# Expert-stage row gathers run five experts ahead over four rotating input buffers

A Trainium2 kernel in raw Bass, reviewed for correctness before it was run.

## The reference

~~~python
import jax, jax.numpy as jnp
from jax import lax
import numpy as np
D_MODEL = 1024
BATCH = 1
SEQ = 1024
DEPTH = 1
DEC_BATCH = 8
DEC_SEQ = 1
PAST_LEN = 8192
PAGE_SIZE = 128
HEAD_DIM = 64
N_Q_HEADS = 8
N_KV_HEADS = 2
Q_PER_KV = N_Q_HEADS // N_KV_HEADS
ATTN_WIDTH = N_Q_HEADS * HEAD_DIM
KV_WIDTH = N_KV_HEADS * HEAD_DIM
WINDOW = 128
ROPE_THETA = 10000.0
GMLP_WIDTH = D_MODEL - ATTN_WIDTH
GMLP_GROUPS = 8
GMLP_GROUP_DIM = GMLP_WIDTH // GMLP_GROUPS
CHUNK = 128
MIX_WIDTH = ATTN_WIDTH + GMLP_WIDTH
Q_END = ATTN_WIDTH
K_END = Q_END + KV_WIDTH
V_END = K_END + KV_WIDTH
U_END = V_END + GMLP_WIDTH
IN_PROJ_WIDTH = U_END + GMLP_WIDTH
N_GROUPS = 4
EXPERTS_PER_GROUP = 8
N_EXPERTS = N_GROUPS * EXPERTS_PER_GROUP
TOP_K = 2
D_EXPERT = 256
EPS = 1e-6
NEG_INF = -1e30
kernel_name = "hymba_swa_sink_gmlp_hier_moe_step"
def rmsnorm(x, g):
    xf = x.astype(jnp.float32)
    y = xf * lax.rsqrt(jnp.mean(xf * xf, axis=-1, keepdims=True) + EPS)
    return (y * g.astype(jnp.float32)).astype(x.dtype)
def layernorm(x, g, b):
    xf = x.astype(jnp.float32)
    mu = jnp.mean(xf, axis=-1, keepdims=True)
    xc = xf - mu
    y = xc * lax.rsqrt(jnp.mean(xc * xc, axis=-1, keepdims=True) + EPS)
    return (y * g.astype(jnp.float32) + b.astype(jnp.float32)).astype(x.dtype)
def rope(x, pos):
    half = HEAD_DIM // 2
    inv_freq = ROPE_THETA ** (-jnp.arange(half, dtype=jnp.float32) * 2.0 / HEAD_DIM)
    ang = pos.astype(jnp.float32)[:, None] * inv_freq[None, :]
    cos = jnp.cos(ang)[:, None, :]
    sin = jnp.sin(ang)[:, None, :]
    xf = x.astype(jnp.float32)
    x1, x2 = xf[..., :half], xf[..., half:]
    return jnp.concatenate([x1 * cos - x2 * sin, x2 * cos + x1 * sin], axis=-1).astype(x.dtype)
def sink_softmax(scores, mask, sinks_kg):
    s = jnp.where(mask, scores, NEG_INF)
    sink = jnp.broadcast_to(sinks_kg.astype(jnp.float32)[:, :, None, None], s.shape[:-1] + (1,))
    p = jax.nn.softmax(jnp.concatenate([s, sink], axis=-1), axis=-1)
    return p[..., :-1]
def mix_inputs(x, norm_g, w_in):
    b, s = x.shape[:2]
    z = rmsnorm(x, norm_g) @ w_in
    q = z[..., :Q_END].reshape(b, s, N_Q_HEADS, HEAD_DIM)
    k = z[..., Q_END:K_END].reshape(b, s, N_KV_HEADS, HEAD_DIM)
    v = z[..., K_END:V_END].reshape(b, s, N_KV_HEADS, HEAD_DIM)
    u = jax.nn.gelu(z[..., V_END:U_END], approximate=False)
    vg = jax.nn.gelu(z[..., U_END:], approximate=False)
    return q, k, v, u, vg
def swa_prompt(q, k, v, sinks):
    b, s = q.shape[:2]
    nb = s // WINDOW
    qb = q.reshape(b, nb, WINDOW, N_KV_HEADS, Q_PER_KV, HEAD_DIM)
    kb = k.reshape(b, nb, WINDOW, N_KV_HEADS, HEAD_DIM)
    vb = v.reshape(b, nb, WINDOW, N_KV_HEADS, HEAD_DIM)
    pad = ((0, 0), (1, 0), (0, 0), (0, 0), (0, 0))
    kk = jnp.concatenate([jnp.pad(kb, pad)[:, :-1], kb], axis=2)
    vv = jnp.concatenate([jnp.pad(vb, pad)[:, :-1], vb], axis=2)
    scores = jnp.einsum('bnqkgd,bnskd->bnkgqs', qb, kk,
                        preferred_element_type=jnp.float32) * (HEAD_DIM ** -0.5)
    blk = jnp.arange(nb, dtype=jnp.int32)[:, None, None] * WINDOW
    qpos = blk + jnp.arange(WINDOW, dtype=jnp.int32)[None, :, None]
    kpos = blk - WINDOW + jnp.arange(2 * WINDOW, dtype=jnp.int32)[None, None, :]
    diff = qpos - kpos
    mask = (diff >= 0) & (diff <= WINDOW) & (kpos >= 0)
    p = sink_softmax(scores, mask[None, :, None, None], sinks.reshape(N_KV_HEADS, Q_PER_KV))
    o = jnp.einsum('bnkgqs,bnskd->bnqkgd', p.astype(vv.dtype), vv)
    return o.reshape(b, s, ATTN_WIDTH)
def swa_sample(q, k_new, v_new, k_cache, v_cache, sinks):
    db, s = q.shape[:2]
    kk = jnp.concatenate([k_cache, k_new], axis=1)
    vv = jnp.concatenate([v_cache, v_new], axis=1)
    qg = q.reshape(db, s, N_KV_HEADS, Q_PER_KV, HEAD_DIM)
    scores = jnp.einsum('bqkgd,bskd->bkgqs', qg, kk,
                        preferred_element_type=jnp.float32) * (HEAD_DIM ** -0.5)
    qpos = WINDOW + jnp.arange(s, dtype=jnp.int32)[:, None]
    kpos = jnp.arange(kk.shape[1], dtype=jnp.int32)[None, :]
    diff = qpos - kpos
    mask = (diff >= 0) & (diff <= WINDOW)
    p = sink_softmax(scores, mask[None, None, None], sinks.reshape(N_KV_HEADS, Q_PER_KV))
    o = jnp.einsum('bkgqs,bskd->bqkgd', p.astype(vv.dtype), vv)
    return o.reshape(db, s, ATTN_WIDTH)
def causal_spatial(w_s):
    tril = jnp.tril(jnp.ones((CHUNK, CHUNK), dtype=bool))
    return jnp.where(tril[None], w_s, jnp.zeros_like(w_s))
def gmlp_prompt(u, vn, w_s, b_s):
    b, s = u.shape[:2]
    vc = vn.reshape(b, s // CHUNK, CHUNK, GMLP_GROUPS, GMLP_GROUP_DIM)
    sp = jnp.einsum('gts,bnsgd->bntgd', causal_spatial(w_s), vc) + b_s.T[None, None, :, :, None]
    return u * sp.reshape(b, s, GMLP_WIDTH)
def gmlp_sample(u, vn, w_s, b_s):
    db, s = u.shape[:2]
    vc = vn.reshape(db, s, GMLP_GROUPS, GMLP_GROUP_DIM)
    wm = causal_spatial(w_s)[:, :s, :s]
    sp = jnp.einsum('gts,bsgd->btgd', wm, vc) + b_s[:, :s].T[None, :, :, None]
    return u * sp.reshape(db, s, GMLP_WIDTH)
def hier_moe(h, w_rg, b_rg, w_re, b_re, w_gate, w_up, w_down):
    shape = h.shape
    t = h.reshape(-1, D_MODEL)
    n = t.shape[0]
    g_logits = jnp.einsum('td,dg->tg', t, w_rg, preferred_element_type=jnp.float32) + b_rg.astype(jnp.float32)
    g_prob = jax.nn.softmax(g_logits, axis=-1)
    g_idx = jnp.argmax(g_logits, axis=-1)
    g_w = jnp.take_along_axis(g_prob, g_idx[:, None], axis=-1)
    e_logits = jnp.einsum('td,dge->tge', t, w_re, preferred_element_type=jnp.float32) + b_re.astype(jnp.float32)
    e_sel = jnp.take_along_axis(e_logits, g_idx[:, None, None], axis=1)[:, 0]
    e_prob = jax.nn.softmax(e_sel, axis=-1)
    top_w, top_i = lax.top_k(e_prob, TOP_K)
    top_w = top_w / jnp.sum(top_w, axis=-1, keepdims=True)
    within = jnp.sum(jax.nn.one_hot(top_i, EXPERTS_PER_GROUP, dtype=jnp.float32) * top_w[..., None], axis=1)
    combine = (jax.nn.one_hot(g_idx, N_GROUPS, dtype=jnp.float32)[:, :, None]
               * within[:, None, :] * g_w[:, :, None]).reshape(n, N_EXPERTS)
    y = jnp.zeros((n, D_MODEL), jnp.float32)
    for e in range(N_EXPERTS):
        hid = jax.nn.silu(t @ w_gate[e]) * (t @ w_up[e])
        y = y + combine[:, e:e + 1] * (hid @ w_down[e]).astype(jnp.float32)
    return y.astype(h.dtype).reshape(shape)
def setup_inputs(seed: int = 0) -> dict:
    key = jax.random.key(seed)
    ks = jax.random.split(key, 24)
    f32 = jnp.float32
    nrm = lambda k, shp, sc: jax.random.normal(k, shp, f32) * sc
    return {
        "x_prompt": nrm(ks[0], (BATCH, SEQ, D_MODEL), 1.0),
        "x_sample": nrm(ks[1], (DEC_BATCH, DEC_SEQ, D_MODEL), 1.0),
        "cache_swa_k": nrm(ks[2], (DEPTH, DEC_BATCH, WINDOW, N_KV_HEADS, HEAD_DIM), 1.0),
        "cache_swa_v": nrm(ks[3], (DEPTH, DEC_BATCH, WINDOW, N_KV_HEADS, HEAD_DIM), 1.0),
        "norm_mix_g": 1.0 + nrm(ks[4], (DEPTH, D_MODEL), 0.02),
        "w_in": nrm(ks[5], (DEPTH, D_MODEL, IN_PROJ_WIDTH), D_MODEL ** -0.5),
        "attn_sinks": nrm(ks[6], (DEPTH, N_Q_HEADS), 0.5),
        "gmlp_ln_g": 1.0 + nrm(ks[7], (DEPTH, GMLP_WIDTH), 0.02),
        "gmlp_ln_b": nrm(ks[8], (DEPTH, GMLP_WIDTH), 0.02),
        "gmlp_w_s": nrm(ks[9], (DEPTH, GMLP_GROUPS, CHUNK, CHUNK), CHUNK ** -0.5),
        "gmlp_b_s": 1.0 + nrm(ks[10], (DEPTH, GMLP_GROUPS, CHUNK), 0.1),
        "w_out": nrm(ks[11], (DEPTH, MIX_WIDTH, D_MODEL), MIX_WIDTH ** -0.5),
        "norm_ffn_g": 1.0 + nrm(ks[12], (DEPTH, D_MODEL), 0.02),
        "router_group_w": nrm(ks[13], (DEPTH, D_MODEL, N_GROUPS), D_MODEL ** -0.5),
        "router_group_b": nrm(ks[14], (DEPTH, N_GROUPS), 0.01),
        "router_expert_w": nrm(ks[15], (DEPTH, D_MODEL, N_GROUPS, EXPERTS_PER_GROUP), D_MODEL ** -0.5),
        "router_expert_b": nrm(ks[16], (DEPTH, N_GROUPS, EXPERTS_PER_GROUP), 0.01),
        "expert_w_gate": nrm(ks[17], (DEPTH, N_EXPERTS, D_MODEL, D_EXPERT), D_MODEL ** -0.5),
        "expert_w_up": nrm(ks[18], (DEPTH, N_EXPERTS, D_MODEL, D_EXPERT), D_MODEL ** -0.5),
        "expert_w_down": nrm(ks[19], (DEPTH, N_EXPERTS, D_EXPERT, D_MODEL), D_EXPERT ** -0.5),
        "final_norm_g": 1.0 + nrm(ks[20], (D_MODEL,), 0.02),
    }
def reference(x_prompt, x_sample, cache_swa_k, cache_swa_v, norm_mix_g, w_in, attn_sinks,
              gmlp_ln_g, gmlp_ln_b, gmlp_w_s, gmlp_b_s, w_out, norm_ffn_g,
              router_group_w, router_group_b, router_expert_w, router_expert_b,
              expert_w_gate, expert_w_up, expert_w_down, final_norm_g):
    xp, xs = x_prompt, x_sample
    s_p = xp.shape[1]
    s_s = xs.shape[1]
    pos_p = jnp.arange(s_p, dtype=jnp.int32)
    pos_s = PAST_LEN + jnp.arange(s_s, dtype=jnp.int32)
    kp_l, vp_l, ks_l, vs_l, gs_l = [], [], [], [], []
    for l in range(DEPTH):
        moe_args = (router_group_w[l], router_group_b[l], router_expert_w[l], router_expert_b[l],
                    expert_w_gate[l], expert_w_up[l], expert_w_down[l])
        q, k, v, u, vg = mix_inputs(xp, norm_mix_g[l], w_in[l])
        q = rope(q, pos_p)
        k = rope(k, pos_p)
        att = swa_prompt(q, k, v, attn_sinks[l])
        vn = layernorm(vg, gmlp_ln_g[l], gmlp_ln_b[l])
        gm = gmlp_prompt(u, vn, gmlp_w_s[l], gmlp_b_s[l])
        xp = xp + jnp.concatenate([att, gm], axis=-1) @ w_out[l]
        xp = xp + hier_moe(rmsnorm(xp, norm_ffn_g[l]), *moe_args)
        kp_l.append(k[:, s_p - WINDOW:])
        vp_l.append(v[:, s_p - WINDOW:])
        q, k, v, u, vg = mix_inputs(xs, norm_mix_g[l], w_in[l])
        q = rope(q, pos_s)
        k = rope(k, pos_s)
        att = swa_sample(q, k, v, cache_swa_k[l], cache_swa_v[l], attn_sinks[l])
        vn = layernorm(vg, gmlp_ln_g[l], gmlp_ln_b[l])
        gm = gmlp_sample(u, vn, gmlp_w_s[l], gmlp_b_s[l])
        xs = xs + jnp.concatenate([att, gm], axis=-1) @ w_out[l]
        xs = xs + hier_moe(rmsnorm(xs, norm_ffn_g[l]), *moe_args)
        ks_l.append(k)
        vs_l.append(v)
        gs_l.append(vn)
    y_prompt = rmsnorm(xp, final_norm_g)
    y_sample = rmsnorm(xs, final_norm_g)
    new_k_prompt = jnp.stack(kp_l, axis=0)
    new_v_prompt = jnp.stack(vp_l, axis=0)
    new_k_sample = jnp.stack(ks_l, axis=0)
    new_v_sample = jnp.stack(vs_l, axis=0)
    new_gmlp_v_sample = jnp.stack(gs_l, axis=0)
    return (y_prompt, y_sample, new_k_prompt, new_v_prompt, new_k_sample, new_v_sample, new_gmlp_v_sample)
_drawn_inputs = setup_inputs
def setup_inputs(seed=0):
    import zlib
    import numpy as np
    out = dict(_drawn_inputs(seed))
    spreads = {}
    factors = {'attn_sinks': 8.0,
     'gmlp_ln_g': 7.819,
     'gmlp_ln_b': 8.267,
     'router_group_b': 12.631,
     'router_expert_b': 3.974,
     'final_norm_g': 8.738,
     'norm_ffn_g': 2.668}
    for name, (base, spread) in spreads.items():
        noise = np.random.default_rng([zlib.crc32(name.encode()), seed]).standard_normal(out[name].shape)
        drawn = base * np.exp(spread * noise) if base else spread * noise
        out[name] = __import__('jax').numpy.asarray(drawn.astype(out[name].dtype))
    for name, factor in factors.items():
        out[name] = (out[name] * factor).astype(out[name].dtype)
    return out
~~~

## The kernel before

This version passed the check below.

Parts that the change does not touch are left out, as marked.

~~~python
from contextlib import ExitStack
import concourse.bass as bass
from concourse import mybir
F32 = mybir.dt.float32
F32R = mybir.dt.float32r
BF16 = mybir.dt.bfloat16
I32 = mybir.dt.int32
U32 = mybir.dt.uint32
ALU = mybir.AluOpType
ACT = mybir.ActivationFunctionType
AX = mybir.AxisListType.X
P = 128
D = 1024
DC = D // P
N_PROMPT = 1024
N_SAMPLE = 8
N_TOK = N_PROMPT + N_SAMPLE
T_P = N_PROMPT // P
T = T_P + 1
HD = 64
NQ = 8
NKV = 2
QPK = NQ // NKV
ATT = NQ * HD
GW = 512
NG = 8
Z_COLS = 1792
WIN = 128
NGRP = 4
EPG = 8
NE = 32
FE = 256
EPS = 1e-6
SCALE = HD ** -0.5
NEG = -1e30
SLOTS = 128
PAST = 8192
OV_LINKS = 5
N_CHUNK = -(-N_TOK // SLOTS)
OOB = 100000.0
Z_GROUPS = [(0, 512), (512, 256), (768, 512), (1280, 512)]
WI_COLS = [(0, 768), (768, 1792)]
N_WI = 2 * DC // 2
N_WO = 4
WO_STAGED = 2
C_ID = 0
C_MF = C_ID + P
C_MR = C_MF + 2 * P
C_IO = C_MR + 2 * P
C_TR = C_IO + P
C_PR = C_TR + P
C_SEL = C_PR + 1
C_INV = C_SEL + N_SAMPLE
C_TILE = C_INV + T
C_CS = C_TILE + T
C_END = C_CS + T * HD
# ... lines 57 to 75 left out
def build(nc, x_rows, cache_k, cache_v, mix_g, w_in, sinks_b, sink_rows, ln_g, ln_b, w_s, b_sT, b_s, w_out, ffn_g,
          w_rg, b_r, w_re, w_gate, w_up, w_down, fin_g, consts,
          y_rows, k_prompt, v_prompt, k_sample, v_sample, g_sample):
    mix_d = nc.dram_tensor("mix_d", [T * P, D], F32).ap()
    h_d = nc.dram_tensor("h_d", [T * P, D], F32).ap()
    y_d = nc.dram_tensor("y_d", [2 * T * P, D], F32).ap()
    ctx = ExitStack()
    with ctx:
        def bank(name, n=1):
            return ctx.enter_context(nc.psum_tensor(name, [P, n * 512], F32))
        def sem(name):
            return ctx.enter_context(nc.semaphore(name))
        psT = [bank("psT0"), bank("psT1")]
        psZ = [bank("psZ0"), bank("psZ1")]
        psS = bank("psS", 2)
        psO = bank("psO")
        psG = bank("psG")
        base = 16512
        r1 = Region(nc, base, 0, 114688)
        r2 = Region(nc, base, 114688, 147456)
        r3 = Region(nc, base, 147456, 212800)
        cst = r3.take("cst", [P, C_END], F32)
        w_of = r3.take("w_of", [P, 2, T], F32)
        small = r3.take("small", [P, 64], F32)
        wi_hi = r1.take("wi_hi", [P, DC, Z_COLS], F32R)
        wi_lo = r1.take("wi_lo", [P, DC, Z_COLS], F32R)
        wi_raw = Region(nc, base, r1.at - 4 * DC * Z_COLS, r1.at).take("wi_raw", [P, DC, Z_COLS], F32)
        wo_stage = [r2.take(f"wo_stage{n}", [P, 2 * D], F32) for n in range(WO_STAGED)]
        x_t = r2.take("x_t", [P, D], F32)
        q_ro = r2.take("q_ro", [P, ATT], F32)
        qT = r2.take("qT", [P, QPK, P], F32)
        a1 = r3.at
        mix_t = r3.take("mix_t", [P, D], F32)
        xT_hi = r3.take("xT_hi", [P, DC, P], F32R)
        xT_lo = r3.take("xT_lo", [P, DC, P], F32R)
        k_ro = r3.take("k_ro", [P, P], F32)
        kT = r3.take("kT", [P, 2 * P], F32)
        v_t = r3.take("v_t", [P, 2, P], F32)
        v_new = r3.take("v_new", [P, P], F32)
        u_t = r3.take("u_t", [P, GW], F32)
        vg_t = r3.take("vg_t", [P, GW], F32)
        vn_t = r3.take("vn_t", [P, GW], F32)
        s_at = r3.at
        s_t = [r3.take(f"s_t{g}", [P, QPK, 2 * P], F32) for g in range(2)]
        s_end = r3.at
        r_tmp = Region(nc, base, s_at, s_end)
        ws_raw = r_tmp.take("ws_raw", [P, NG, P], F32)
        kc_t = r_tmp.take("kc_t", [P, N_SAMPLE, P], F32)
        pT = r3.take("pT", [P, 2 * QPK, P], F32)
        lng = r3.take("lng", [P, GW], F32)
        lnb = r3.take("lnb", [P, GW], F32)
        wsT = r3.take("wsT", [P, NG, P], F32)
        rope_a = r3.take("rope_a", [P, ATT], F32)
        rope_b = r3.take("rope_b", [P, ATT], F32)
        junk = r3.take("junk", [P, D], BF16)
        kcT = r3.take("kcT", [P, N_SAMPLE, P], F32)
        csr = r3.take("csr", [P, HD], F32)
        sink_t = r3.take("sink_t", [P, NQ], F32)
        bsT = r3.take("bsT", [P, NG], F32)
        gmix = r3.take("gmix", [P, DC], F32)
        st = r3.take("st", [P, 64], F32)
        sinkr = r3.take("sinkr", [P, 1], F32)
        w00 = r3.take("w00", [P, NG], F32)
        b00 = r3.take("b00", [P, NG], F32)
        r_s = Region(nc, base, r2.at, 147456)
        vc_t = r_s.take("vc_t", [P, N_SAMPLE, P], F32)
        sT_s = r_s.take("sT_s", [P, NKV, 32], F32)
        prod = r_s.take("prod", [P, 64], F32)
        s_s = r_s.take("s_s", [64, 132], F32)
        pT_s = r_s.take("pT_s", [P, 64], F32)
        selp = r_s.take("selp", [64, N_SAMPLE], F32)
        d_s = r_s.take("d_s", [N_SAMPLE, 64], F32)
        oT_s = r_s.take("oT_s", [P, N_SAMPLE, QPK], F32)
        q1 = Region(nc, base, 0, 114688)
        wo_hi = q1.take("wo_hi", [P, DC, D], F32R)
        wo_lo = q1.take("wo_lo", [P, DC, D], F32R)
        wo_in = Region(nc, base, q1.at - 4 * DC * D, q1.at).take("wo_in", [P, DC, D], F32)
        x1a = Region(nc, base, 114688, 147456).take("x1a", [P, T_P, D], F32)
        s2 = Region(nc, base, a1, 212800)
        x1b = s2.take("x1b", [P, D], F32)
        at4 = s2.at
        m_t = [s2.take(f"m_t{b}", [P, D], F32) for b in range(2)]
        h_t = s2.take("h_t", [P, D], F32)
        hT = s2.take("hT", [P, DC, P], F32)
        at4_end = s2.at = s_at
        mT_hi = [s2.take(f"mT_hi{b}", [P, DC, P], F32R) for b in range(2)]
        mT_lo = [s2.take(f"mT_lo{b}", [P, DC, P], F32R) for b in range(2)]
        at3, at3_end = s_at, s2.at
        ffg = s2.take("ffg", [P, D], F32)
        junk2 = s2.take("junk2", [P, D], BF16)
        w_r = s2.take("w_r", [P, DC, NGRP + NE], F32)
        b_rt = s2.take("b_rt", [P, NGRP + NE], F32)
        logits = s2.take("logits", [P, T, NGRP + NE], F32)
        s3 = Region(nc, base, s2.at, 212800)
        idx_src = s3.take("idx_src", [P, NE], I32)
        idx_dst = s3.take("idx_dst", [P, NE], I32)
        rk = s3.take("rk", [P, 2, T], F32)
        rhs_t = s3.take("rhs_t", [P, 2, T, 3 * NE], BF16)
        s3b = Region(nc, base, at3, at3_end)
        one_e = s3b.take("one_e", [P, 2, T, NE], F32)
        m_bf = s3b.take("m_bf", [P, T, NE], BF16)
        rank_s = s3b.take("rank_s", [P, T, NE], F32)
        tmp_e = s3b.take("tmp_e", [P, T, NE], F32)
        g8 = [s3b.take(f"g8_{n}", [P, T, EPG], F32) for n in range(6)]
        c9 = [s3b.take(f"c9_{n}", [P, T], F32) for n in range(12)]
        oh_r = s3b.take("oh_r", [P, 2, T, P], BF16)
        tr_bf = s3b.take("tr_bf", [P, P], BF16)
        on_bf = s3b.take("on_bf", [P, P], BF16)
        tab = s3b.take("tab", [P, 3 * NE], F32)
        tab2 = s3b.take("tab2", [P, 3, NE], F32)
        cnt_i = s3b.take("cnt_i", [P, 1], I32)
        wg = []
        wd = []
        wd_lo = []
        wd_hi = Region(nc, base, 57344, 65536).take("wd_hi", [P, 2, D], F32R)
        for n, at in enumerate([65536, 90112, 0, 24576]):
            e = Region(nc, base, at, at + 24576)
            wg.append(e.take(f"wg{n}", [P, 2, DC, FE], F32))
            wd.append(e.take(f"wd{n}", [P, 2, D], F32))
            wd_lo.append(Region(nc, base, e.at - 8 * D, e.at).take(f"wd_lo{n}", [P, 2, D], F32R))
        s4 = Region(nc, base, at4, at4_end)
        xg = [s4.take(f"xg{b}", [P, D], F32) for b in range(2)]
        xg += [Region(nc, base, at, at + 4 * D).take(f"xg{2 + n}", [P, D], F32) for n, at in enumerate([49152, 53248])]
        y_t = [s4.take(f"y_t{b}", [P, D], F32) for b in range(2)]
        y_t += [s3.take(f"y_t{b}", [P, D], F32) for b in (2, 3)]
        sg = s4.take("sg", [P, FE], F32)
        s4b = Region(nc, base, s3b.at, at3_end)
        hid = s4b.take("hid", [P, FE], F32)
        hidT_hi = s4b.take("hidT_hi", [P, 2, P], F32R)
        ic_src = s4b.take("ic_src", [P, 4], I32)
        ic_dst = s4b.take("ic_dst", [P, 4], I32)
        s4c = Region(nc, base, at3_end, at3_end + 4 * D + 2 * D)
        xgT = s4c.take("xgT", [P, DC, P], F32)
        hidT_lo = s4c.take("hidT_lo", [P, 2, P], F32R)
        hidT = Region(nc, base, s4c.at - 4 * 2 * P, s4c.at).take("hidT", [P, 2, P], F32)
        s6 = Region(nc, base, at4, at4 + 8 * D)
        fing = s6.take("fing", [P, D], F32)
        junk3 = s6.take("junk3", [P, D], BF16)
        fst = s6.take("fst", [P, 2, 4], F32)
        s6y = Region(nc, base, 0, 57344)
        yy = [s6y.take(f"yy{b}", [P, 2, D], F32) for b in range(4)]
        ident = cst[:, C_ID:C_ID + P]
        def x1(t):
            if isinstance(t, int) and t == T_P:
                return x1b[:]
            return x1a[:, t, :] if isinstance(t, int) else x1a[:, bass.ds(t, 1), :].squeeze(1)
        def rows(ap, t, n=P):
            return ap[t * P:t * P + n, :] if isinstance(t, int) else ap[bass.ds(t * P, n), :]
        s_settled = sem("s_settled")
        s_cst = sem("s_cst")
        s_small = sem("s_small")
        s_gmix = sem("s_gmix")
        s_ws = sem("s_ws")
        s_kc = sem("s_kc")
        s_vc = sem("s_vc")
        s_wi = [sem(f"s_wi{n}") for n in range(N_WI)]
        s_wo = [sem(f"s_wo{n}") for n in range(N_WO)]
        s_x = sem("s_x")
        s_whi = sem("s_whi")
        s_wlo = sem("s_wlo")
        s_zero = sem("s_zero")
        s_wmask = sem("s_wmask")
        s_tset = sem("s_tset")
        s_eset_a = sem("s_eset_a")
        s_eset_v = sem("s_eset_v")
        s_sq = sem("s_sq")
        s_rstd = sem("s_rstd")
        s_xTp = sem("s_xTp")
        s_xh = sem("s_xh")
        s_xl = sem("s_xl")
        s_z = sem("s_z")
        s_csr = sem("s_csr")
        s_qr = sem("s_qr")
        s_kr = sem("s_kr")
        s_qkTp = sem("s_qkTp")
        s_qT = sem("s_qT")
        s_kT = sem("s_kT")
        s_v = sem("s_v")
# ... lines 254 to 1064 left out
        def _(dve):
# ... lines 1066 to 1095 left out
            def rope(src, n, dst):
# ... lines 1097 to 1103 left out
                tt(dst[0], a[:, :, 0, :], b[:, :, 1, :], ALU.subtract)
                return tt(dst[1], a[:, :, 1, :], b[:, :, 0, :], ALU.add)
            def rope_q(t):
                dve.wait_ge(s_rstd, t + 1)
# ... lines 1108 to 1125 left out
            def softmax(t, g):
# ... lines 1127 to 1133 left out
                stt(out=s_t[g][:], in0=psS[:].rearrange("p (c s) -> p c s", c=QPK), scalar=SCALE, in1=mask,
                    op0=ALU.mult, op1=ALU.add).then_inc(s_sm, 1)
                dve.wait_ge(s_sm, 2 * t + g + 1)
                mx = st[:, 44 + 4 * g:48 + 4 * g]
# ... lines 1138 to 1149 left out
            def att_out(t, g):
                dve.wait_ge(s_p, 2 * t + g + 1)
                r = st[:, 52 + 4 * g:56 + 4 * g]
                step(tt(r, st[:, 16 + 4 * g:20 + 4 * g], st[:, 32 + 4 * g:36 + 4 * g], ALU.add))
                step(nc.vector.reciprocal(r, r))
                dve.wait_ge(s_pv, 2 * t + g + 1)
# ... lines 1156 to 1159 left out
            def gm_out(t):
# ... lines 1161 to 1165 left out
                step(tt(half.rearrange("p (g d) -> p g d", g=NG), psG[:].rearrange("p (g d) -> p g d", g=NG),
                        bsT[:].unsqueeze(2).to_broadcast([P, NG, HD]), ALU.add))
                tt(half, half, u_t[:], ALU.mult).then_inc(s_gmo, 1)
            def norm_v(t):
# ... lines 1170 to 1177 left out
                dve.wait_ge(s_lnr, t + 1)
                stt(out=vn_t[:], in0=vn_t[:], scalar=st[:, 6:7], in1=lnb[:], op0=ALU.mult, op1=ALU.add).then_inc(s_vn, 1)
            def k_out(t):
                dve.wait_ge(s_qkTp, 2 * t + 2)
# ... lines 1182 to 1243 left out
            def sample_gmlp():
# ... lines 1245 to 1250 left out
                step(tt(m3, v3, w00[0:N_SAMPLE, :].unsqueeze(2).to_broadcast([N_SAMPLE, NG, HD]), ALU.mult))
                step(tt(m3, m3, b00[0:N_SAMPLE, :].unsqueeze(2).to_broadcast([N_SAMPLE, NG, HD]), ALU.add))
                step(tt(mix_t[0:N_SAMPLE, ATT:D], mix_t[0:N_SAMPLE, ATT:D], u_t[0:N_SAMPLE, :], ALU.mult))
            def sample_maxima():
# ... lines 1255 to 1262 left out
            def sample_weights():
                dve.wait_ge(s_sa, 1)
                step(tt(st[0:64, 45:46], st[0:64, 42:43], st[0:64, 43:44], ALU.add))
                step(nc.vector.reciprocal(st[0:64, 45:46], st[0:64, 45:46]))
                ts(s_s[:, 0:P + 1], s_s[:, 0:P + 1], st[0:64, 45:46], None, ALU.mult).then_inc(s_sv, 1)
# ... lines 1268 to 1295 left out
            def residual(t, b, h):
# ... lines 1297 to 1299 left out
                part = x1(t)[:, h * 512:(h + 1) * 512]
                tt(part, part, psZ[h][:], ALU.add).then_inc(s_x1, 1)
            def h_rows(t):
                dve.wait_ge(s_r2, t + 1)
# ... lines 1304 to 1315 left out
            def logits_out(t):
                dve.wait_ge(s_lg, t + 1)
                dst = logits[:, t, :] if isinstance(t, int) else logits[:, bass.ds(t, 1), :].squeeze(1)
                tt(dst, psG[:, 0:NGRP + NE], b_rt[:], ALU.add).then_inc(s_lgo, 1)
            def stage2(t, b):
                first = isinstance(t, int) and t == 0
# ... lines 1322 to 1335 left out
                else:
                    logits_out(t - 1)
                h_rows(t)
            sample_products()
            split_out(0)
            sample_cache_scores()
            m_lo(0, 0)
            split_out(1)
            sample_maxima()
            split_out(2)
            split_out(3)
            sample_weights()
            stage2(0, 0)
            with dve.Fori(1, T_P - 2, 2) as t:
                stage2(t, 1)
                stage2(t + 1, 0)
            stage2(T_P - 1, 1)
            stage2(T_P, 0)
            h_out(T_P)
            logits_out(T_P)
            dve.wait_ge(s_lgo, T)
            dve.wait_ge(s_op, 2 * T)
            red = nc.vector.tensor_reduce
            lg = logits[:, :, 0:NGRP]
            gmax, gsum, gidx = c9[0], c9[1], c9[2]
            b9 = lambda a, n: a[:, 0:T].unsqueeze(2).to_broadcast([P, T, n])
            io = lambda n: cst[:, C_IO:C_IO + n].unsqueeze(1).to_broadcast([P, T, n])
            step(red(gmax[:], lg, AX, ALU.max))
            tt(g8[0][:, :, 0:4], lg, b9(gmax, 4), ALU.subtract).then_inc(s_ra, 1)
            step(tt(g8[1][:, :, 0:4], lg, b9(gmax, 4), ALU.is_equal))
            def first_of(eq, n, tmp, idx, onehot):
                step(stt(out=tmp, in0=eq, scalar=-64.0, in1=io(n), op0=ALU.mult, op1=ALU.add))
                step(red(idx[:], tmp, AX, ALU.min))
                step(ts(idx[:], idx[:], 64.0, None, ALU.add))
                step(tt(onehot, io(n), b9(idx, n), ALU.is_equal))
            first_of(g8[1][:, :, 0:4], 4, g8[1][:, :, 0:4], gidx, g8[1][:, :, 0:4])
            le = logits[:, :, NGRP:].rearrange("p t (g e) -> p t g e", g=NGRP)
            for g in range(NGRP):
                o = g8[1][:, :, g:g + 1].to_broadcast([P, T, EPG])
                dst = tmp_e[:, :, g * EPG:(g + 1) * EPG]
                last = tt(dst, le[:, :, g, :], o, ALU.mult)
            step(last)
            esel, e2 = g8[2], g8[3]
            step(red(esel[:], tmp_e[:].rearrange("p t (g e) -> p t e g", g=NGRP), AX, ALU.add))
            m1, m2, i1, i2 = c9[3], c9[4], c9[5], c9[7]
            step(red(m1[:], esel[:], AX, ALU.max))
            step(tt(g8[4][:], esel[:], b9(m1, 8), ALU.is_equal))
            first_of(g8[4][:], 8, g8[4][:], i1, g8[5][:])
            step(stt(out=e2[:], in0=g8[5][:], scalar=NEG, in1=esel[:], op0=ALU.mult, op1=ALU.add))
            step(red(m2[:], e2[:], AX, ALU.max))
            step(tt(g8[4][:], e2[:], b9(m2, 8), ALU.is_equal))
            first_of(g8[4][:], 8, g8[4][:], i2, g8[5][:])
            tt(c9[6][:], m2[:], m1[:], ALU.subtract).then_inc(s_ra, 1)
            step(stt(out=gidx[:], in0=gidx[:], scalar=float(EPG), in1=cst[:, C_INV:C_INV + T], op0=ALU.mult, op1=ALU.add))
            tt(i1[:], gidx[:], i1[:], ALU.add)
            step(tt(i2[:], gidx[:], i2[:], ALU.add))
            tt(one_e[:, 0], io(NE), b9(i1, NE), ALU.is_equal)
            step(tt(one_e[:, 1], io(NE), b9(i2, NE), ALU.is_equal))
            cp(tr_bf[:], cst[:, C_TR:C_TR + P])
            nc.vector.memset(on_bf[:], 1.0)
            tt(m_bf[:], one_e[:, 0], one_e[:, 1], ALU.add).then_inc(s_rv, 1)
            for k in range(2):
                ts(rhs_t[:, k, :, 0:NE], one_e[:, k], cst[:, C_PR:C_PR + 1], None, ALU.mult)
                tt(rhs_t[:, k, :, NE:2 * NE], one_e[:, k],
                   cst[:, C_TILE:C_TILE + T].unsqueeze(2).to_broadcast([P, T, NE]), ALU.mult)
                ts(rhs_t[:, k, :, 2 * NE:3 * NE], one_e[:, k], float(k + 1), None, ALU.mult)
            dve.wait_ge(s_rp, 1)
            cp(rank_s[:].rearrange("p t e -> p (t e)"), psZ[0][:, 0:T * NE])
            step(red(c9[9][:, 0:1], psZ[1][:, 0:NE], AX, ALU.max))
            cp(cnt_i[:], c9[9][:, 0:1])
            for k in range(2):
                step(tt(tmp_e[:], one_e[:, k], rank_s[:], ALU.mult))
                step(red(rk[:, k, :], tmp_e[:], AX, ALU.add))
            def one_hots(done):
                for k in range(2):
                    last = tt(oh_r[:, k], io(P), b9(rk[:, k, :], P), ALU.is_equal)
                last.then_inc(done, 1)
            def table_out(link, done):
                link(cp(tab[:], psG[:, 0:3 * NE]))
                a, b, c = tab[:, 0:NE], tab[:, NE:2 * NE], tab[:, 2 * NE:3 * NE]
                ts(tab2[:, 0, :], c, 0.0, OOB, ALU.is_equal, ALU.mult)
                link(stt(out=tab2[:, 1, :], in0=b, scalar=float(P), in1=a, op0=ALU.mult, op1=ALU.add))
                link(stt(out=tab2[:, 2, :], in0=tab2[:, 1, :], scalar=2.0, in1=c, op0=ALU.mult, op1=ALU.add))
                tt(idx_src[:], tab2[:, 1, :], tab2[:, 0, :], ALU.add)
                link(stt(out=tab2[:, 2, :], in0=tab2[:, 2, :], scalar=-1.0, in1=tab2[:, 0, :], op0=ALU.add, op1=ALU.add))
                cp(idx_dst[:], tab2[:, 2, :]).then_inc(done, 1)
            one_hots(s_rv)
            dve.wait_ge(s_sa, 2)
            step(red(gsum[:], g8[0][:, :, 0:4], AX, ALU.add))
            dve.wait_ge(s_sa, 3)
            step(ts(c9[8][:], c9[6][:], 1.0, None, ALU.add))
            step(tt(c9[8][:], c9[8][:], gsum[:], ALU.mult))
            step(nc.vector.reciprocal(w_of[:, 0, :], c9[8][:]))
            step(tt(w_of[:, 1, :], w_of[:, 0, :], c9[6][:], ALU.mult))
            dve.wait_ge(s_rp, 2)
            table_out(step, s_idx)
            dve.wait_ge(s_idx, 1)
            def col(ap, e):
                return ap[:, e:e + 1] if isinstance(e, int) else ap[:, bass.ds(e, 1)]
            def src_rows(e, k):
                if not (isinstance(e, int) and e < 4):
                    dve.wait_ge(s_ga[k], (e - k) * 4)
                cp(ic_src[:, k:k + 1], col(idx_src, e)).then_inc(s_isrc, 1)
            def dst_rows(e, k):
                if not (isinstance(e, int) and e < 4):
                    dve.wait_ge(s_sc4[k], (e - k) * 4)
                cp(ic_dst[:, k:k + 1], col(idx_dst, e)).then_inc(s_idst, 1)
            def into_hid(u):
                halves = lambda a: a.rearrange("p (q c) -> p q c", c=2)
                return tt(hid[:].rearrange("p (c q) -> p q c", c=2), halves(sg[:]), halves(u), ALU.mult)
            def g_out(e):
                dve.wait_ge(s_gTp, 2 * e + 2)
                if not (isinstance(e, int) and e == 0):
                    dve.wait_ge(s_gu, e)
                cp(xgT[:, 4:8, :].rearrange("p c t -> p (c t)"), psT[1][:]).then_inc(s_gTv, 1)
            def hid_lo(e):
                dve.wait_ge(s_dTh, e + 1)
                tt(hidT_lo[:].rearrange("p c t -> p (c t)"), psO[:, 0:256],
                   hidT_hi[:].rearrange("p c t -> p (c t)").bitcast(F32), ALU.subtract).then_inc(s_dTl, 1)
            def down_lo(e, k):
                dve.wait_ge(s_wd[k], (e - k + 4) * 4)
                dve.wait_ge(s_wdh, e + 1)
                tt(wd_lo[k][:], wd[k][:], wd_hi[:].bitcast(F32), ALU.subtract).then_inc(s_wdl, 1)
            def y_out(e, k):
                dve.wait_ge(s_dn, e + 1)
                if not (isinstance(e, int) and e < 4):
                    dve.wait_ge(s_sc4[k], (e - k) * 4)
                cp(y_t[k][:, 512:D], psS[:, 512:D]).then_inc(s_yv, 1)
            def stage4(e, k):
                b = k % 2
                dve.wait_ge(s_sg, e + 1)
                if not (isinstance(e, int) and e == 0):
                    dve.wait_ge(s_dTp, e)
                into_hid(psZ[b][:, FE:2 * FE]).then_inc(s_hid, 1)
                if not (isinstance(e, int) and e == NE - 1):
                    g_out(e + 1)
                if not (isinstance(e, int) and e == 0):
                    y_out(e - 1, (k + 3) % 4)
                hid_lo(e)
                if not (isinstance(e, int) and e >= NE - 4):
                    src_rows(e + 4, k)
                if not (isinstance(e, int) and e == NE - 1):
                    dst_rows(e + 1, (k + 1) % 4)
                down_lo(e, k)
            for k in range(4):
                src_rows(k, k)
            dst_rows(0, 0)
            g_out(0)
            for k in range(4):
                stage4(k, k)
            with dve.Fori(4, NE - 7, 4) as e:
                for k in range(4):
                    stage4(e + k, k)
            for k in range(4):
                stage4(NE - 4 + k, k)
            y_out(NE - 1, 3)
            most = dve.value_load(cnt_i[0:1, 0:1], min_val=0, max_val=N_TOK)
            with dve.If(most > SLOTS):
                link = Chain(dve, o_step)
                with dve.Fori(0, N_CHUNK - 1) as m:
                    link.n = m * OV_LINKS
                    flat = rk[:].rearrange("p k t -> p (k t)")
                    link(ts(flat, flat, -float(SLOTS), None, ALU.add))
                    one_hots(o_oh)
                    dve.wait_ge(o_tab, m + 1)
                    table_out(link, o_idx)
                    dve.wait_ge(o_idx, m + 1)
                    settle(dve)
                    with dve.Fori(0, NE) as e:
                        n = m * NE + e
                        dve.wait_ge(o_free, n + 1)
                        cp(ic_src[:, 0:1], idx_src[:, bass.ds(e, 1)])
                        cp(ic_dst[:, 0:1], idx_dst[:, bass.ds(e, 1)]).then_inc(o_ic, 1)
                        dve.wait_ge(o_gTp, 2 * n + 2)
                        cp(xgT[:, 4:8, :].rearrange("p c t -> p (c t)"), psT[1][:]).then_inc(o_gTv, 1)
                        dve.wait_ge(o_sg, n + 1)
                        into_hid(psZ[0][:, FE:2 * FE]).then_inc(o_hid, 1)
                        dve.wait_ge(o_dn, n + 1)
                        cp(y_t[0][:, 512:D], psS[:, 512:D]).then_inc(o_y, 1)
            dve.wait_ge(o_done, 1)
            def sum_rows(t):
                n = N_SAMPLE if t == T_P else P
                dve.wait_ge(s_yy[t % 4], (t // 4 + 1) * 16)
                step(stt(out=x1(t)[0:n], in0=yy[t % 4][0:n, 0, :], scalar=w_of[0:n, 0, t:t + 1], in1=x1(t)[0:n],
                         op0=ALU.mult, op1=ALU.add))
                stt(out=x1(t)[0:n], in0=yy[t % 4][0:n, 1, :], scalar=w_of[0:n, 1, t:t + 1], in1=x1(t)[0:n],
                    op0=ALU.mult, op1=ALU.add).then_inc(s_ysum, 1)
            def scale_rows(t):
                n = N_SAMPLE if t == T_P else P
                dve.wait_ge(s_fr, t + 1)
                dve.wait_ge(s_ysum, t + 1)
                dve.wait_ge(s_fg, 16)
                stt(out=x1(t)[0:n], in0=x1(t)[0:n], scalar=fst[0:n, t % 2, 2:3], in1=fing[0:n], op0=ALU.mult,
                    op1=ALU.mult).then_inc(s_fo, 1)
            for t in range(T):
                sum_rows(t)
                if t > 0:
                    scale_rows(t - 1)
            scale_rows(T_P)
        @block.gpsimd
        def _(pool):
            link = Chain(pool, pool_step)
            ptt = nc.gpsimd.tensor_tensor
            nc.gpsimd.memset(small[:, 1:2], -0.5)
            nc.gpsimd.memset(small[:, 2:3], 1.0 / D)
            link(nc.gpsimd.memset(small[:, 3:4], EPS))
            def rsqrt(out, src, tmp, done, n=P, mean=True):
                if mean:
                    link(ptt(tmp, src, small[0:n, 2:3], ALU.mult))
                link(ptt(tmp, tmp if mean else src, small[0:n, 3:4], ALU.add))
                ptt(out, tmp, small[0:n, 1:2], ALU.pow).then_inc(done, 1)
            def row_scale(t):
                pool.wait_ge(s_sq, t + 1)
                rsqrt(st[:, 2:3], st[:, 0:1], st[:, 1:2], s_rstd)
            def ln_scale(t):
                pool.wait_ge(s_var, t + 1)
                rsqrt(st[:, 6:7], st[:, 4:5], st[:, 5:6], s_lnr, mean=False)
            row_scale(0)
            pool.wait_ge(s_ws, 16)
            nc.gpsimd.affine_select(out=ws_raw[:], in_=ws_raw[:], compare_op=ALU.is_ge, fill=0.0, base=0,
                                    pattern=[[0, NG], [-1, P]], channel_multiplier=1).then_inc(s_wmask, 1)
            n1 = link.n
            with pool.Fori(0, T_P) as t:
                link.n = 3 * t + n1
                row_scale(t + 1)
                ln_scale(t)
            link.n = n1 + 3 * T_P
            ln_scale(T_P)
            def h_scale(t):
                pool.wait_ge(s_sq2, t + 1)
                if not (isinstance(t, int) and t == 0):
                    pool.wait_ge(s_h, t)
                rsqrt(small[:, 10:11], small[:, 8:9], small[:, 9:10], s_r2)
            h_scale(0)
            n2 = link.n
            with pool.Fori(1, T) as t:
                link.n = 2 * t - 2 + n2
                h_scale(t)
            link.n = n2 + 2 * T_P
            def gather(k, done):
                nc.gpsimd.indirect_dma_start(xg[k][:], None, h_d, bass.IndirectOffsetOnAxis(ic_src[:, k:k + 1].bitcast(U32), 0),
                                             bounds_check=T * P - 1, oob_is_err=False).then_inc(done, 16)
            def scatter(k, done):
                nc.gpsimd.indirect_dma_start(y_d, bass.IndirectOffsetOnAxis(ic_dst[:, k:k + 1].bitcast(U32), 0), y_t[k][:], None,
                                             bounds_check=2 * T * P - 1, oob_is_err=False).then_inc(done, 16)
            def gather4(e, k):
                pool.wait_ge(s_isrc, e + 1)
                if not (isinstance(e, int) and e < 4):
                    pool.wait_ge(s_gTp, 2 * e - 6)
                settle(pool)
                gather(k, s_ga[k])
            def stage4(e, k):
                if not (isinstance(e, int) and e >= NE - 4):
                    gather4(e + 4, k)
                pool.wait_ge(s_idst, e + 1)
                pool.wait_ge(s_ya, e + 1)
                pool.wait_ge(s_yv, e + 1)
                settle(pool)
                scatter(k, s_sc4[k])
            pool.wait_ge(s_mTp, 2 * T)
            pool.wait_ge(s_op, 2 * T)
            for k in range(4):
                last = nc.gpsimd.memset(xg[k][:], 0.0)
            last.then_inc(s_zx, 1)
            pool.wait_ge(s_hst, 16 * T)
            pool.wait_ge(s_zx, 1)
            for k in range(4):
                gather4(k, k)
            for k in range(4):
                stage4(k, k)
            with pool.Fori(4, NE - 7, 4) as e:
                for k in range(4):
                    stage4(e + k, k)
            for k in range(4):
                stage4(NE - 4 + k, k)
            for k in range(4):
                pool.wait_ge(s_sc4[k], NE // 4 * 16)
            most = pool.value_load(cnt_i[0:1, 0:1], min_val=0, max_val=N_TOK)
            with pool.If(most > SLOTS):
                with pool.Fori(0, (N_CHUNK - 1) * NE) as n:
                    pool.sem_inc(o_free, 1)
                    pool.wait_ge(o_ic, n + 1)
                    settle(pool)
                    gather(0, o_ga)
                    pool.wait_ge(o_ya, n + 1)
                    pool.wait_ge(o_y, n + 1)
                    settle(pool)
                    scatter(0, o_sc)
                    pool.wait_ge(o_sc, 16 * n + 16)
            pool.sem_inc(o_done, 1)
            def final_scale(t, b, n=P):
                pool.wait_ge(s_fsq, t + 1)
                if not (isinstance(t, int) and t < 2):
                    pool.wait_ge(s_fo, t - 1)
                rsqrt(fst[0:n, b, 2:3], fst[0:n, b, 0:1], fst[0:n, b, 1:2], s_fr, n)
            final_scale(0, 0)
            final_scale(1, 1)
            n6 = link.n
            with pool.Fori(2, T_P - 1, 2) as t:
                link.n = 2 * t - 4 + n6
                final_scale(t, 0)
                final_scale(t + 1, 1)
            link.n = n6 + 2 * T_P - 4
            final_scale(T_P, 0, N_SAMPLE)
def shape_constants():
    import numpy as np
    c = np.zeros((P, C_END), np.float32)
    r = np.arange(P)
    c[:, C_ID:C_ID + P] = np.eye(P)
    causal = np.where(r[None, :] <= r[:, None], 0.0, NEG)
    c[:, C_MF:C_MF + P] = NEG
    c[:, C_MF + P:C_MF + 2 * P] = causal
    c[:, C_MR:C_MR + P] = np.where(r[None, :] >= r[:, None], 0.0, NEG)
    c[:, C_MR + P:C_MR + 2 * P] = causal
    c[:, C_IO:C_IO + P] = r[None, :]
    c[:, C_TR:C_TR + P] = r[:, None] < r[None, :]
    c[:, C_PR] = r
    q = np.arange(64)
    c[q, C_SEL + (q % 32) // QPK] = 1.0
    c[N_SAMPLE:, C_INV + T_P] = 1000.0
    c[:, C_TILE:C_TILE + T] = np.arange(T)[None, :]
    inv_freq = (10000.0 ** (-np.arange(HD // 2) * 2.0 / HD)).astype(np.float32)
    for t in range(T):
        pos = (t * P + r if t < T_P else np.full(P, PAST)).astype(np.float32)
        angle = (pos[:, None] * inv_freq[None, :]).astype(np.float64)
        c[:, C_CS + t * HD:C_CS + t * HD + 32] = np.cos(angle)
        c[:, C_CS + t * HD + 32:C_CS + (t + 1) * HD] = np.sin(angle)
    return c
def kernel(**inputs):
    import numpy as np
    import concourse.bacc as bacc
    from concourse.bass_utils import run_bass_kernel_spmd
    a = {k: np.asarray(v) for k, v in inputs.items()}
    x_rows = np.zeros((T * P, D), a["x_prompt"].dtype)
    x_rows[:N_PROMPT] = a["x_prompt"].reshape(N_PROMPT, D)
    x_rows[N_PROMPT:N_TOK] = a["x_sample"].reshape(N_SAMPLE, D)
    sinks = a["attn_sinks"].reshape(NKV, 1, QPK)
    arrays = dict(
        x_rows=x_rows,
        cache_k=a["cache_swa_k"].reshape(N_SAMPLE, WIN, P),
        cache_v=a["cache_swa_v"].reshape(N_SAMPLE, WIN, P),
        mix_g=np.ascontiguousarray(a["norm_mix_g"].reshape(DC, P).T),
        w_in=a["w_in"].reshape(D, Z_COLS),
        sinks_b=a["attn_sinks"].reshape(1, NQ),
        sink_rows=np.ascontiguousarray(np.broadcast_to(sinks, (NKV, N_SAMPLE, QPK)).reshape(64, 1)),
        ln_g=a["gmlp_ln_g"].reshape(1, GW),
        ln_b=a["gmlp_ln_b"].reshape(1, GW),
        w_s=a["gmlp_w_s"].reshape(NG, P, P),
        b_sT=np.ascontiguousarray(a["gmlp_b_s"].reshape(NG, P).T),
        b_s=a["gmlp_b_s"].reshape(NG, P),
        w_out=a["w_out"].reshape(D, D),
        ffn_g=a["norm_ffn_g"].reshape(1, D),
# ... lines 1688 to 1699 left out
    aps = {n: nc.dram_tensor(n, v.shape, mybir.dt.from_np(v.dtype), kind="ExternalInput").ap() for n, v in arrays.items()}
    aps |= {n: nc.dram_tensor(n, s, F32, kind="ExternalOutput").ap() for n, s in outs.items()}
# ... lines 1702 to 1709 left out
~~~

## The change

The expert loop fetches token rows by indirect DMA into four rotating `xg` buffers. The change issues each gather one expert earlier: during expert `e`, Pool starts the gather for `e + 5` as soon as the buffer of expert `e + 1` has been transposed. DVE copies the matching index column on the same schedule, expert 4 is primed before the loop, and `idx_src` gets one more column so the rolled loop's last index stays in range. More gather latency should be hidden behind expert compute.

~~~diff
--- before.py
+++ after.py
@@ -166,9 +166,9 @@
         w_r = s2.take("w_r", [P, DC, NGRP + NE], F32)
         b_rt = s2.take("b_rt", [P, NGRP + NE], F32)
         logits = s2.take("logits", [P, T, NGRP + NE], F32)
         s3 = Region(nc, base, s2.at, 212800)
-        idx_src = s3.take("idx_src", [P, NE], I32)
+        idx_src = s3.take("idx_src", [P, NE + 1], I32)
         idx_dst = s3.take("idx_dst", [P, NE], I32)
         rk = s3.take("rk", [P, 2, T], F32)
         rhs_t = s3.take("rhs_t", [P, 2, T, 3 * NE], BF16)
         s3b = Region(nc, base, at3, at3_end)
@@ -1415,9 +1415,9 @@
                 a, b, c = tab[:, 0:NE], tab[:, NE:2 * NE], tab[:, 2 * NE:3 * NE]
                 ts(tab2[:, 0, :], c, 0.0, OOB, ALU.is_equal, ALU.mult)
                 link(stt(out=tab2[:, 1, :], in0=b, scalar=float(P), in1=a, op0=ALU.mult, op1=ALU.add))
                 link(stt(out=tab2[:, 2, :], in0=tab2[:, 1, :], scalar=2.0, in1=c, op0=ALU.mult, op1=ALU.add))
-                tt(idx_src[:], tab2[:, 1, :], tab2[:, 0, :], ALU.add)
+                tt(idx_src[:, 0:NE], tab2[:, 1, :], tab2[:, 0, :], ALU.add)
                 link(stt(out=tab2[:, 2, :], in0=tab2[:, 2, :], scalar=-1.0, in1=tab2[:, 0, :], op0=ALU.add, op1=ALU.add))
                 cp(idx_dst[:], tab2[:, 2, :]).then_inc(done, 1)
             one_hots(s_rv)
             dve.wait_ge(s_sa, 2)
@@ -1471,17 +1471,18 @@
                     g_out(e + 1)
                 if not (isinstance(e, int) and e == 0):
                     y_out(e - 1, (k + 3) % 4)
                 hid_lo(e)
-                if not (isinstance(e, int) and e >= NE - 4):
-                    src_rows(e + 4, k)
+                if not (isinstance(e, int) and e >= NE - 5):
+                    src_rows(e + 5, (k + 1) % 4)
                 if not (isinstance(e, int) and e == NE - 1):
                     dst_rows(e + 1, (k + 1) % 4)
                 down_lo(e, k)
             for k in range(4):
                 src_rows(k, k)
             dst_rows(0, 0)
             g_out(0)
+            src_rows(4, 0)
             for k in range(4):
                 stage4(k, k)
             with dve.Fori(4, NE - 7, 4) as e:
                 for k in range(4):
@@ -1584,10 +1585,10 @@
                     pool.wait_ge(s_gTp, 2 * e - 6)
                 settle(pool)
                 gather(k, s_ga[k])
             def stage4(e, k):
-                if not (isinstance(e, int) and e >= NE - 4):
-                    gather4(e + 4, k)
+                if not (isinstance(e, int) and e >= NE - 5):
+                    gather4(e + 5, (k + 1) % 4)
                 pool.wait_ge(s_idst, e + 1)
                 pool.wait_ge(s_ya, e + 1)
                 pool.wait_ge(s_yv, e + 1)
                 settle(pool)
@@ -1600,8 +1601,9 @@
             pool.wait_ge(s_hst, 16 * T)
             pool.wait_ge(s_zx, 1)
             for k in range(4):
                 gather4(k, k)
+            gather4(4, 0)
             for k in range(4):
                 stage4(k, k)
             with pool.Fori(4, NE - 7, 4) as e:
                 for k in range(4):
~~~

## The check

The check is the build for the chip, then a run in the instruction-level simulator with its race detector on. The run must end, and the outputs must be finite and agree with the reference within bounds. The ways it can end:

A. it passes
B. a data race: two accesses to the same memory (SBUF, PSUM or DRAM) that nothing orders, a PSUM bank conflict among them
C. a semaphore race: a wait that different increments can meet, or an increment or clear that is not ordered with a wait and can change what the wait sees
D. deadlock or hang: instructions wait on each other for ever, whether the build finds the cycle, the simulator stops, or the run times out
E. NaN or inf turns up in an output or on the way
F. wrong values: finite, but they differ from the reference by more than the check allows
G. a read of memory that was never written or still holds another tile's data, or an access out of bounds
H. the build refuses the kernel: no space, an operand or instruction that the hardware rules do not allow, or a check of the builder such as low-precision accumulation
I. the chip stops the program with an error

## The review, before the run

**Buffer rotation.** Expert `e + 5` uses slot `(k + 1) % 4`, which last held expert `e + 1`. `gather4` waits `s_gTp >= 2 * e - 6`, which for `e + 5` is `2e + 4`. That is exactly both transposes of expert `e + 1`, so `xg` is not overwritten early. The primed `gather4(4, 0)` waits for 2, the transposes of expert 0. Safe.

**Index column.** `src_rows(e + 5, (k + 1) % 4)` waits `s_ga[k] >= (e - k) * 4`. For expert 5, slot 1, that is 16, so gather 1 has landed before `ic_src` column 1 is rewritten. Safe.

**Deadlock.** Pool `stage4(e)` needs `s_isrc >= e + 6` and `s_gTp >= 2e + 4` before scatter `e`. DVE reaches `src_rows(e + 5)` after `g_out(e + 1)`, `y_out(e - 1)` and `hid_lo(e)`. Of these, only `y_out(e - 1)` needs a scatter, that of `e - 5`. The `dst_rows(e + 1)` that needs scatter `e - 3` comes after it. In the visible code this closes no cycle. At the start, `src_rows(4, 0)` follows `g_out(0)`, which matches Pool's order.

**Trip counts.** `Fori(4, NE - 7, 4)` gives e = 4, 8, ..., 24, so the rolled body covers experts 4 to 27. Inside it `e` is not an int, so the guard `isinstance(e, int) and e >= NE - 5` never suppresses anything. The old lookahead ended exactly at 27 + 4 = 31. The new one performs `src_rows(32, 0)` and `gather4(32, 0)`, for an expert that does not exist. `s_isrc` reaches 33 and meets the wait of 33; `s_gTp >= 58` is met by expert 28. The extra gather is therefore really issued.

**Contents of column 32.** `table_out` writes only `idx_src[:, 0:NE]`, so nothing writes the extra column. With packed regions, each tile rounded up to 32 bytes, `idx_src` starts 46656 bytes after `a1` and the column lies at 46784. The stage-1 `junk` tile spans 46080 to 48128, so these bytes hold old stage-1 scratch if `junk` is fully written. A check for never-written memory may then stay silent. Large stale integers are dropped by `bounds_check` with `oob_is_err=False`. Rows holding zero fetch row 0 of `h_d`. The data feed no result.

**Completion of gather 32: the place that deserves the least trust.** It writes `xg[0]` and raises `s_ga[0]` from 128 to 144. The highest visible wait on that semaphore is 128, in `src_rows(32, 0)`. Transposing experts 0 to 31 needs no more than 128 either. Before `o_done`, Pool waits only `s_sc4[k] >= NE // 4 * 16`, which are scatter completions. The Trainium skill's page "DMA: Bandwidth & Descriptors" states that sharing a queue does not order two DMAs and that only the full completion count shows the data has landed. So whether the later scatters cover the gather is in doubt.

**Reuse of that memory.** `s6 = Region(nc, base, at4, at4 + 8 * D)` places `fing` first, at `at4`. `s4` also starts at `at4` with `xg[0]`. The 4096 bytes per partition coincide exactly. The final-norm weight load can be ordered after Pool's program point or the transposes, but nobody waits for the gather's own count. That may be an unordered write against write, and then against `in1=fing[0:n]`. In practice the gather probably lands long before, so the values would probably be right, but a detector based on ordering may report it. The overflow path would also reuse `xg[0]` and `ic_src`, but it runs only if an expert exceeds 128 rows; the mean is about 64.5.

**Space and shape.** `s3` grows by 32 bytes. Packed, `y_t[3]` ends at 212512, below 212800, and modest alignment also fits. `bass.ds(e, 1)` reaches column 32 of 33, in bounds. The 32-byte shifts of `rk`, `rhs_t` and `y_t` keep element alignment.

**Numerics.** Real experts use the same indices and arithmetic as before.

Chances: A 0.17, B 0.58, C 0.03, D 0.03, E 0.01, F 0.02, G 0.13, H 0.02, I 0.01.

Forecast: B

## The result

The version read memory that it had not written, or went out of bounds.

~~~text
RuntimeError: Attempt to read data for sbuf tensor idx_src_116 (id: 73) accessed memory that's potentially conflicting with
  - junk_80 (line 65, 
~~~

## The repair

A later version passed the same check. Against the failing version:

~~~diff
--- before.py
+++ after.py
@@ -161,19 +161,19 @@
         mT_hi = [s2.take(f"mT_hi{b}", [P, DC, P], F32R) for b in range(2)]
         mT_lo = [s2.take(f"mT_lo{b}", [P, DC, P], F32R) for b in range(2)]
         at3, at3_end = s_at, s2.at
         ffg = s2.take("ffg", [P, D], F32)
         junk2 = s2.take("junk2", [P, D], BF16)
         w_r = s2.take("w_r", [P, DC, NGRP + NE], F32)
         b_rt = s2.take("b_rt", [P, NGRP + NE], F32)
         logits = s2.take("logits", [P, T, NGRP + NE], F32)
         s3 = Region(nc, base, s2.at, 212800)
-        idx_src = s3.take("idx_src", [P, NE + 1], I32)
+        idx_src = s3.take("idx_src", [P, NE], I32)
         idx_dst = s3.take("idx_dst", [P, NE], I32)
         rk = s3.take("rk", [P, 2, T], F32)
         rhs_t = s3.take("rhs_t", [P, 2, T, 3 * NE], BF16)
         s3b = Region(nc, base, at3, at3_end)
         one_e = s3b.take("one_e", [P, 2, T, NE], F32)
         m_bf = s3b.take("m_bf", [P, T, NE], BF16)
         rank_s = s3b.take("rank_s", [P, T, NE], F32)
         tmp_e = s3b.take("tmp_e", [P, T, NE], F32)
         g8 = [s3b.take(f"g8_{n}", [P, T, EPG], F32) for n in range(6)]
@@ -1410,19 +1410,19 @@
                 for k in range(2):
                     last = tt(oh_r[:, k], io(P), b9(rk[:, k, :], P), ALU.is_equal)
                 last.then_inc(done, 1)
             def table_out(link, done):
                 link(cp(tab[:], psG[:, 0:3 * NE]))
                 a, b, c = tab[:, 0:NE], tab[:, NE:2 * NE], tab[:, 2 * NE:3 * NE]
                 ts(tab2[:, 0, :], c, 0.0, OOB, ALU.is_equal, ALU.mult)
                 link(stt(out=tab2[:, 1, :], in0=b, scalar=float(P), in1=a, op0=ALU.mult, op1=ALU.add))
                 link(stt(out=tab2[:, 2, :], in0=tab2[:, 1, :], scalar=2.0, in1=c, op0=ALU.mult, op1=ALU.add))
-                tt(idx_src[:, 0:NE], tab2[:, 1, :], tab2[:, 0, :], ALU.add)
+                tt(idx_src[:], tab2[:, 1, :], tab2[:, 0, :], ALU.add)
                 link(stt(out=tab2[:, 2, :], in0=tab2[:, 2, :], scalar=-1.0, in1=tab2[:, 0, :], op0=ALU.add, op1=ALU.add))
                 cp(idx_dst[:], tab2[:, 2, :]).then_inc(done, 1)
             one_hots(s_rv)
             dve.wait_ge(s_sa, 2)
             step(red(gsum[:], g8[0][:, :, 0:4], AX, ALU.add))
             dve.wait_ge(s_sa, 3)
             step(ts(c9[8][:], c9[6][:], 1.0, None, ALU.add))
             step(tt(c9[8][:], c9[8][:], gsum[:], ALU.mult))
             step(nc.vector.reciprocal(w_of[:, 0, :], c9[8][:]))
@@ -1478,23 +1478,23 @@
                     dst_rows(e + 1, (k + 1) % 4)
                 down_lo(e, k)
             for k in range(4):
                 src_rows(k, k)
             dst_rows(0, 0)
             g_out(0)
             src_rows(4, 0)
             for k in range(4):
                 stage4(k, k)
-            with dve.Fori(4, NE - 7, 4) as e:
+            with dve.Fori(4, NE - 11, 4) as e:
                 for k in range(4):
                     stage4(e + k, k)
-            for k in range(4):
-                stage4(NE - 4 + k, k)
+            for e in range(NE - 8, NE):
+                stage4(e, e % 4)
             y_out(NE - 1, 3)
             most = dve.value_load(cnt_i[0:1, 0:1], min_val=0, max_val=N_TOK)
             with dve.If(most > SLOTS):
                 link = Chain(dve, o_step)
                 with dve.Fori(0, N_CHUNK - 1) as m:
                     link.n = m * OV_LINKS
                     flat = rk[:].rearrange("p k t -> p (k t)")
                     link(ts(flat, flat, -float(SLOTS), None, ALU.add))
                     one_hots(o_oh)
@@ -1599,23 +1599,23 @@
                 last = nc.gpsimd.memset(xg[k][:], 0.0)
             last.then_inc(s_zx, 1)
             pool.wait_ge(s_hst, 16 * T)
             pool.wait_ge(s_zx, 1)
             for k in range(4):
                 gather4(k, k)
             gather4(4, 0)
             for k in range(4):
                 stage4(k, k)
-            with pool.Fori(4, NE - 7, 4) as e:
+            with pool.Fori(4, NE - 11, 4) as e:
                 for k in range(4):
                     stage4(e + k, k)
-            for k in range(4):
-                stage4(NE - 4 + k, k)
+            for e in range(NE - 8, NE):
+                stage4(e, e % 4)
             for k in range(4):
                 pool.wait_ge(s_sc4[k], NE // 4 * 16)
             most = pool.value_load(cnt_i[0:1, 0:1], min_val=0, max_val=N_TOK)
             with pool.If(most > SLOTS):
                 with pool.Fori(0, (N_CHUNK - 1) * NE) as n:
                     pool.sem_inc(o_free, 1)
                     pool.wait_ge(o_ic, n + 1)
                     settle(pool)
                     gather(0, o_ga)
~~~

## Which parts matter

Each of these was run through the same check:

- the repair without its part at lines 1419 to 1419 (from `tt(idx_src[:, 0:NE], tab2[:, 1, :], tab2[:, 0, :], ALU.add)`) of the failing version: passed the check
- only the part of the repair at lines 170 to 170 (from `idx_src = s3.take("idx_src", [P, NE + 1], I32)`) of the failing version: was refused by the build ("IndexError: For AP AP { tensor: Py(0x7f2452c46b60), offset: Int(0), ap: BoxedI64Pairs([[32, 128], [1, 32]]), const_val: None, runtime_checks: RuntimeChecks(None), dep_tracking_offset: None }, index DynSlice(start=RuntimeValue(val=BinaryOp(left=RuntimeValue(val=RegisterHandles(handles=(RegisterHandle(name="DVE_DVE___fori_4272_i_snap_4275", engine=DVE),)), min_val=4, max_val=24, guaranteed_mod_val=0, out_of_modulus=1), right=RuntimeValue(val=8, min_val=8, max_val=8, guaranteed_mod_val=0, out_of_modulus=8), op=add), min_val=12, max_val=32, guaranteed_mod_va")
- only the part of the repair at lines 1419 to 1419 (from `tt(idx_src[:, 0:NE], tab2[:, 1, :], tab2[:, 0, :], ALU.add)`) of the failing version: was refused by the build ("AssertionError: tensor_tensor free size mismatch: AP[0] has 33 elements per partition, AP[1] has 32 elements per partition /   line 1704, in kernel: build(nc, **aps) /   line 1064, in build: @block.vector")
- only the part of the repair at lines 1487 to 1491 (from `with dve.Fori(4, NE - 7, 4) as e:`) of the failing version: deadlocked ("DeadlockException: Deadlock detected! / simulate(): machine quiescent with 34 timeline(s) still parked — deadlock: /   core 0 I-2518: parked on DeviceAcquire { device: Engine { engine: PE, component: WAIT_STAGE }, role: OTHER, parts: DeviceParts { mask: 65535, mode: 0 } }")
- the repair without its part at lines 170 to 170 (from `idx_src = s3.take("idx_src", [P, NE + 1], I32)`) of the failing version: was refused by the build ("AssertionError: tensor_tensor free size mismatch: AP[0] has 33 elements per partition, AP[1] has 32 elements per partition /   line 1704, in kernel: build(nc, **aps) /   line 1064, in build: @block.vector")
- the repair without its part at lines 1487 to 1491 (from `with dve.Fori(4, NE - 7, 4) as e:`) of the failing version: was refused by the build ("IndexError: For AP AP { tensor: Py(0x7f7078542b60), offset: Int(0), ap: BoxedI64Pairs([[32, 128], [1, 32]]), const_val: None, runtime_checks: RuntimeChecks(None), dep_tracking_offset: None }, index DynSlice(start=RuntimeValue(val=BinaryOp(left=RuntimeValue(val=RegisterHandles(handles=(RegisterHandle(name="DVE_DVE___fori_4272_i_snap_4275", engine=DVE),)), min_val=4, max_val=24, guaranteed_mod_val=0, out_of_modulus=1), right=RuntimeValue(val=8, min_val=8, max_val=8, guaranteed_mod_val=0, out_of_modulus=8), op=add), min_val=12, max_val=32, guaranteed_mod_va")

## Why

The lookahead grew from four experts to five, but the rolled loops kept the bounds that suited four. `Fori(4, NE - 7, 4)` runs e = 4, 8, ..., 24, so its body handles experts 4 to 27. Inside it `e` is a loop value, so `if not (isinstance(e, int) and e >= NE - 5):` never suppresses anything. For expert 27 (e = 24, k = 3) DVE therefore calls `src_rows(32, 0)`, for an expert that does not exist.

The builder's own range agrees. In the two runs where `idx_src` has 32 columns and DVE keeps `NE - 7`, the refused index is the loop value plus 8, with `min_val=12, max_val=32`. Enlarging the tile to `[P, NE + 1]` lets that index past the bounds check. Nothing fills the extra column: `tt(idx_src[:, 0:NE], ...)` writes columns 0 to 31 only.

In the last rolled trip, `cp(ic_src[:, k:k + 1], col(idx_src, e))` thus reads column 32. If `Region.take` packs tiles in order, each rounded up to 32 bytes (its code is left out), `idx_src` starts 46656 bytes after `a1` and column 32 lies at 46784. The stage-1 tile `junk` covers 46080 to 48128. The message fits: the read through `idx_src_116` touches bytes that the simulator still assigns to `junk_80`. Columns 0 to 31 had been rewritten by `table_out`, so they give no such complaint.

The repair ends both rolled loops one trip earlier. `Fori(4, NE - 11, 4)` stops at e = 20, covering experts 4 to 23, and its furthest lookahead is 28. Experts 24 to 31 then run with Python integers. The guard now works: expert 26 requests 31, and expert 27 and later request nothing. This cures the fault, since neither the read of column 32 nor the gather for expert 32 is issued any more.

DVE and Pool must change together. With only the DVE part (lines 1487 to 1491) the run deadlocked. By count, Pool still issues `gather4(32, 0)` in stage 27, ahead of scatter 27, and waits there for `s_isrc` to reach 33, while DVE now raises it only to 32. DVE, in stage 30, comes to `dst_rows(31, 3)`, which needs `s_sc4[3] >= 112`, the seventh scatter in slot 3, that of expert 27. So Pool waits for an increment DVE never makes, and DVE waits for the scatter Pool has not issued. The printed dump names only a PE instruction; this placement comes from the code.

Returning `idx_src` to `[P, NE]` does not remove the bad access. Alone, it makes the build refuse it with an `IndexError`. Kept in the repair, it makes the builder guard the bound. The change at line 1419 has nothing to do with the cure: the repair without it passed, because `0:NE` is the whole row when the tile has 32 columns. The two size refusals (33 elements against 32) only show that a 33-column tile cannot be written with the whole-row form.

By the code, the two loop changes alone, with 33 columns and the `0:NE` write kept, should also be enough; not run. The Pool part alone, and the repair without it, were not run. Whether the unwaited gather for expert 32 would also have been reported as a race against `fing` is not settled: that gather waits for `s_isrc` to reach 33, an increment of the very copy whose read was refused.

## On a chip

No chip run is shown. By the code, the stale column feeds only a surplus gather into `xg[0]`, whose data no expert uses; `bounds_check` with `oob_is_err=False` is set for wild indices. Nothing visible waits for that gather's own count; before `o_done` Pool waits only for scatter completions, among them those of scatters issued after it.

## The review in hindsight

The review named the cause but chose another letter. It counted the rolled trips to expert 27, found the inert guard and `src_rows(32, 0)`, saw that only columns 0 to 31 are written, and even placed column 32 inside `junk`.

The step that went wrong is "A check for never-written memory may then stay silent." It assumed the only question was whether the bytes had ever been written. Letter G also covers memory that "still holds another tile's data", and a read through `idx_src` of bytes last owned by `junk` is that case. The overlap the review computed was the evidence for G, yet it was used to argue the read down to 0.13.

Order in the code points the same way. The DVE copy of column 32 raises the increment that Pool's `gather4(32, 0)` waits for, and a race with the load of `fing`, whose code is left out, needs that gather to be issued. Even if the unwaited gather is a real race, the refused read comes first.

## What to carry to other kernels

When a prefetch distance grows, recompute the furthest index from the last trip of the rolled loop: a guard written as `isinstance(e, int) and ...` does nothing there. The cure here was to peel the tail earlier, on each engine whose loop body issues the lookahead (DVE and Pool). A tile enlarged to let an index fit only moves the fault past the builder's bounds check if nothing writes the new element. Reading another tile's old bytes through an unwritten column, as the DVE copy did here, is itself a fault to the simulator.
